# A change to a kernel

A Trainium2 kernel in Tile for eight cores. Each change is traced through the code before it is run; then its result is given, and at the end why.

## The inputs

From the reference program:

~~~python
D_MODEL = 1024
BATCH = 1
SEQ = 1024
DEPTH = 2
DEC_BATCH = 1
DEC_SEQ = 512
PAST_LEN = 128
HEAD_DIM = 64
CONV_WIDTH = D_MODEL // 2
CONV_K = 3
SWA_HEADS = D_MODEL // 128
SWA_KV_HEADS = SWA_HEADS // 4
WINDOW = 128
AX_HEADS = D_MODEL // 128
AX_KV_HEADS = AX_HEADS // 4
DIFF_HEADS = D_MODEL // 256
MEM_HEADS = 4
N_MEM = 256
GRID_W = 64
Q_BLOCK = 128
ROPE_THETA = 10000.0
EPS = 1e-6
NEG = -1e30
SWA_Q = SWA_HEADS * HEAD_DIM
SWA_KV = SWA_KV_HEADS * HEAD_DIM
AX_Q = AX_HEADS * HEAD_DIM
AX_KV = AX_KV_HEADS * HEAD_DIM
DIFF_QK = 2 * DIFF_HEADS * HEAD_DIM
DIFF_V = DIFF_HEADS * 2 * HEAD_DIM
MEM_WIDTH = MEM_HEADS * HEAD_DIM
MIX_WIDTH = CONV_WIDTH + SWA_Q + MEM_WIDTH
EVEN_SPLITS = (CONV_WIDTH, CONV_WIDTH, CONV_WIDTH, SWA_Q, SWA_KV, SWA_KV, MEM_WIDTH, MIX_WIDTH)
ODD_SPLITS = (AX_Q, AX_KV, AX_KV, DIFF_QK, DIFF_QK, DIFF_V, MEM_WIDTH, MIX_WIDTH)
IN_WIDTH = sum(EVEN_SPLITS)
N_EVEN = (DEPTH + 1) // 2
N_ODD = DEPTH // 2
_drawn_inputs = setup_float32
def setup_float32(seed: int = 0) -> dict:
    key = jax.random.key(0)
    ks = jax.random.split(key, 18)
    f32 = jnp.float32
    nrm = lambda k, shp, sc: jax.random.normal(k, shp, f32) * sc
    gain = lambda k, shp: 1.0 + 0.02 * jax.random.normal(k, shp, f32)
    return {
        'x_prompt': nrm(ks[0], (BATCH, SEQ, D_MODEL), 1.0),
        'x_sample': nrm(ks[1], (DEC_BATCH, DEC_SEQ, D_MODEL), 1.0),
        'mem_prompt': nrm(ks[2], (BATCH, N_MEM, D_MODEL), 1.0),
        'mem_sample': nrm(ks[3], (DEC_BATCH, N_MEM, D_MODEL), 1.0),
        'norm_g': gain(ks[4], (DEPTH, D_MODEL)),
        'w_in': nrm(ks[5], (DEPTH, D_MODEL, IN_WIDTH), D_MODEL ** -0.5),
        'w_out': nrm(ks[6], (DEPTH, MIX_WIDTH, D_MODEL), MIX_WIDTH ** -0.5),
        'mem_norm_g': gain(ks[7], (DEPTH, D_MODEL)),
        'w_mem_kv': nrm(ks[8], (DEPTH, D_MODEL, 2 * MEM_WIDTH), D_MODEL ** -0.5),
        'mem_qk_g': gain(ks[9], (DEPTH, 2, HEAD_DIM)),
        'conv_w': nrm(ks[10], (N_EVEN, CONV_K, CONV_WIDTH), CONV_K ** -0.5),
        'swa_qk_g': gain(ks[11], (N_EVEN, 2, HEAD_DIM)),
        'swa_sink': nrm(ks[12], (N_EVEN, SWA_HEADS), 0.5),
        'ax_qk_g': gain(ks[13], (N_ODD, 2, HEAD_DIM)),
        'diff_qk_g': gain(ks[14], (N_ODD, 2, HEAD_DIM)),
        'diff_lambda': nrm(ks[15], (N_ODD, 4, HEAD_DIM), 0.1),
        'diff_subln_g': gain(ks[16], (N_ODD, 2 * HEAD_DIM)),
    }
def setup_float32(seed=0):
    import zlib
    import numpy as np
    out = dict(_drawn_inputs(seed))
    spreads = {}
    factors = {'norm_g': 3.167,
     'mem_norm_g': 8.0,
     'mem_qk_g': 8.0,
     'swa_qk_g': 8.0,
     'swa_sink': 8.0,
     'ax_qk_g': 8.0,
     'diff_qk_g': 8.0,
     'diff_subln_g': 8.0}
    for name, (base, spread) in spreads.items():
        noise = np.random.default_rng([zlib.crc32(name.encode()), seed]).standard_normal(out[name].shape)
        drawn = base * np.exp(spread * noise) if base else spread * noise
        out[name] = __import__('jax').numpy.asarray(drawn.astype(out[name].dtype))
    for name, factor in factors.items():
        out[name] = (out[name] * factor).astype(out[name].dtype)
    return out
def setup_inputs():
    return {k: jnp.asarray(v).astype(jnp.bfloat16) for k, v in setup_float32(0).items()}
~~~

## The kernel

This version passes the check below. Parts that the changes do not touch are left out, as marked.

~~~python
import math
import ml_dtypes
import numpy as np
import concourse.bass as bass
from concourse import mybir, replica_groups as rg
from concourse.libnrt import PhysicalAddress
BF = mybir.dt.bfloat16
HF = mybir.dt.float16
F32 = mybir.dt.float32
AF = mybir.ActivationFunctionType
ALU = mybir.AluOpType
AX = mybir.AxisListType
GROUPS = [list(range(8))]
EPS = 1e-6
# ... lines 15 to 46 left out
        ps = np.arange(64) + 64 * c
# ... lines 48 to 75 left out
def kernel(tc, ins, outs):
    nc = tc.nc
    PE, V, S, G, SY = nc.tensor, nc.vector, nc.scalar, nc.gpsimd, nc.sync
# ... lines 79 to 85 left out
    with ExitStack() as es:
        cst = es.enter_context(tc.tile_pool(name="cst", bufs=1))
        wp = es.enter_context(tc.tile_pool(name="wp", bufs=6))
        wk = es.enter_context(tc.tile_pool(name="wk", bufs=2))
# ... lines 90 to 94 left out
        psS = pses.enter_context(tc.tile_pool(name="psS", bufs=2, space=bass.MemoryType.PSUM))
        psO = pses.enter_context(tc.tile_pool(name="psO", bufs=1, space=bass.MemoryType.PSUM))
        def pA(shape=(128, 512), dt=F32):
            return psA.tile(list(shape), dt, name="pA", tag="pA")
        def pG(shape=(128, 512), dt=F32):
            return psG.tile(list(shape), dt, name="pG", tag="pG")
# ... lines 101 to 118 left out
        S.dma_start(out=GrA[16:32, :], in_=ins["norm_g"][:, :].rearrange("l (k p) -> (l k) p", p=128))
        S.dma_start(out=GrA[32:48, :], in_=ins["mem_norm_g"][:, :].rearrange("l (k p) -> (l k) p", p=128))
# ... lines 121 to 128 left out
        perm1, perm2 = ca[:, 260:388], ca[:, 388:516]
# ... lines 130 to 136 left out
        def loadw(name, l, c0, c1, after=None):
# ... lines 138 to 184 left out
        def pow_neg_half(dst, src, n, rows=slice(0, 128)):
            if n < 3:
                G.tensor_tensor(dst, src, nhalf[rows, 0:n], ALU.pow)
                return
            y = wk.tile([128, 32], F32, name="nw", tag="nw", bufs=4)
            t = wk.tile([128, 32], F32, name="nt", tag="nt", bufs=4)
            yv, tv = y[rows, 0:n], t[rows, 0:n]
            V.tensor_scalar(yv.bitcast(mybir.dt.int32), src.bitcast(mybir.dt.int32), -0.5, 1595932665.0, ALU.mult, ALU.add)
            for it, (c0, c1) in enumerate(((-0.703952253, 0.703952253 * 2.38924456), (-0.5, 1.5))):
                V.tensor_tensor(tv, yv, yv, ALU.mult)
                V.scalar_tensor_tensor(tv, tv, c0, src, ALU.mult, ALU.mult)
                V.scalar_tensor_tensor(dst if it == 1 else yv, tv, c1, yv, ALU.add, ALU.mult)
# ... lines 197 to 218 left out
        ms.enter_context(tc.manual_schedule(engines={mybir.EngineType.DVE, mybir.EngineType.Pool}))
        to = norm_rows(XO, 128, "xo")
# ... lines 221 to 232 left out
        def mm8(ps, lhsT, rhs, n=8):
            for k in range(n):
                PE.matmul(ps, lhsT=lhsT(k), rhs=rhs(k), start=(k == 0), stop=(k == n - 1))
        def rstd_hilo(st, n, rows, a, b, nm_):
            v = wk.tile([128, 32], F32, name="hv", tag="hv", bufs=4)
# ... lines 238 to 245 left out
        def bcast_mm(ps, hi, lo, c0, cn, rows):
            m = 128 // cn
            for g in range(cn):
                for j, t_ in enumerate((hi, lo)):
                    PE.matmul(ps[m * g:m * g + m], lhsT=t_[0:rows, c0 + g:c0 + g + 1].to_broadcast([rows, m]),
                              rhs=ident[0:rows, 0:rows], start=(j == 0), stop=(j == 1))
        rq0 = rope_tab(sl["c196"], sl["s196"], 196, 0, "rq0", early)
        def mm8p(ps, w, j, rhs):
            for k in range(8):
                for g in range(2):
                    PE.matmul(ps[64 * g:64 * g + 64], lhsT=w[:, k, 256 * g + 64 * j:256 * g + 64 * j + 64], rhs=rhs(k),
                              start=(k == 0), stop=(k == 7))
# ... lines 258 to 266 left out
        P0, S0 = slice(1, 129), slice(131, 195)
# ... lines 268 to 274 left out
        def q_gemm(pr):
# ... lines 276 to 278 left out
            qb = early.tile([128, 2, 196], HF, name="qb", tag="qb", bufs=2)
            S.copy(qb[:], ps[:, :, :])
            sq = wk.tile([128, 2, 196], BF, name="sq", tag="sq")
# ... lines 282 to 303 left out
        q0 = q_gemm(0)
# ... lines 305 to 315 left out
        def mq_block(ps, w, base, rhs, n):
            for i in range(2):
                mm8(ps[:, i, :], lambda k: w[:, k, base + 128 * i:base + 128 * i + 128], rhs)
        mqT = [cst.tile([128, 2, 128], HF if l == 0 else BF, name=f"mqT{l}") for l in range(2)]
        mqbd = [cst.tile([128, 2, 128], HF if l == 0 else BF, name=f"mqbd{l}") for l in range(2)]
        def mq_evac(l, ps, st, pc, sc):
            n = ps.shape[2]
            G.memset(mqbd[l][:], 0.0)
            sq = wk.tile([128, 2, 196], BF, name="sq", tag="sq")
            S.activation(sq[:, :, 0:n], ps, AF.Square)
            S.copy(mqT[l][:], ps[:, :, pc])
            for g in range(2):
                h = slice(64 * g, 64 * g + 64)
                V.tensor_copy(mqbd[l][h, :, 64 * g:64 * g + 64], ps[h, :, sc])
            for i in range(2):
                head_stats(st, sq[:, i, 0:n], 16 + 2 * i, pc, sc)
        ps = pG((128, 2, 196))
# ... lines 333 to 335 left out
            v = wk.tile([128, 32], F32, name="hv", tag="hv", bufs=4)
# ... lines 337 to 341 left out
        scl0 = cst.tile([128, 32], F32, name="scl0")
# ... lines 343 to 369 left out
        _, khi, klo = rstd_hilo(kst[:, 0:12], 12, 128, 1.0 / 64, EPS, "k0")
# ... lines 371 to 404 left out
        def evac(dst, src):
            evn[0] += 1
            if evn[0] % 2:
                S.copy(dst, src)
            else:
                V.tensor_copy(dst, src)
        def small(n=4, nm_="sm"):
            return wk.tile([128, n], F32, name=nm_, tag=nm_, bufs=4)
# ... lines 413 to 479 left out
        def mem_v():
            mvp = pG((128, 256))
            for l in range(2):
                mm8(mvp[64 * l:64 * l + 64, :], lambda k: mT[l][:, k, :], lambda k: wm[l][:, k, 256:512])
            S.copy(msend[:, 256:512], mvp[:, :])
            mst = pA((64, 8))
# ... lines 486 to 488 left out
        def mem_send():
            mhi, mlo = mem_rs
            mbc = pA((128, 4, 64))
            for i in range(4):
                bcast_mm(mbc[:, i, :], mhi, mlo, 2 * i, 2, 64)
# ... lines 494 to 499 left out
            for l in range(2):
# ... lines 501 to 504 left out
                if l == 0:
                    wo[0] = cst.tile([128, 10, 1024], BF, name="wo", tag="wo")
                    G.tensor_copy(wo[0][:, :, 0:1], mall[:, 0, 0:10].unsqueeze(2))
# ... lines 508 to 510 left out
        def swa_prompt(u):
            P = wk.tile([128, 4, 384], HF, name="P", tag="P")
            sm, bias = small(4, "sum"), small(4, "bias")
            for jj in range(2):
                j = 2 * u + jj
                sp = [psS.tile([128, 512], F32, name="S", tag="S") for _ in range(2)]
                for g in range(2):
                    PE.matmul(sp[g][:, 0:384], lhsT=qT0[G_[g], j, :], rhs=kT0[G_[g], 0:384], start=True, stop=True)
                softmax_masked([sp[g][:, 0:384] for g in range(2)], P, 384, scl0[:, 2 * j:2 * j + 2], 2 * jj, sl["mp"], nskj[:, j, :], bias, sm)
                yield
            sink_sums(sm, bias, skj[:, 2 * u:2 * u + 2, :])
            D = diags(sm, 4)
            yield
            yield from swa_pv(P, D, [(i, 128 * i, 128) for i in range(3)],
                              lambda O, g: gated(0, slice(4 + 2 * u, 6 + 2 * u), G_[g], O[G_[g], :].rearrange("p (a b c) -> p a b c", a=2, b=2)[:, :, g, :],
                                                 P0, slice(0, 128)))
        def swa_sample():
            P = wk.tile([128, 4, 384], HF, name="P", tag="P")
            sm, bias = small(4, "sum"), small(4, "bias")
            for jj in range(2):
                sp = [psS.tile([128, 512], F32, name="S", tag="S") for _ in range(2)]
                for i in range(2):
                    PE.matmul(sp[i][:, 0:320], lhsT=qbd0[:, 2 * jj + i, :], rhs=kT0[:, 384:704], start=True, stop=True)
                softmax_masked([t[:, 0:320] for t in sp], P, 320, scl0[:, 20 + 2 * jj:22 + 2 * jj], 2 * jj, sl["ms"],
                               nsks[:, 2 * jj:2 * jj + 2], bias, sm)
                yield
            sink_sums(sm, bias, sks[:])
            D = diags(sm, 4)
            yield
            yield from swa_pv(P, D, [(3, 0, 128), (4, 128, 64), (5, 192, 128)],
                              lambda O, g: gated(0, slice(4, 8), G_[g], O[G_[g], :].rearrange("p (a b c) -> p a b c", a=4, b=2)[:, :, g, :],
                                                 S0, slice(128, 192)))
        def swa_pv(P, D, tiles, fin):
            O, PTs = None, []
            for i in range(4):
                if i < 3:
                    vt, a0, n = tiles[i]
                    T = pA((128, 4, 128))
                    for s_ in range(4):
                        PE.matmul(T[0:n, s_, :], lhsT=P[:, s_, a0:a0 + n], rhs=D[:, s_, :], start=True, stop=True)
                    PT = wk.tile([128, 4, 128], HF, name="PT", tag="PT", bufs=3)
                    evac(PT[0:n], T[0:n])
                    PTs.append(PT)
                if i:
                    if O is None:
                        O = psO.tile([128, 512], F32, name="O", tag="O")
                    vt, a0, n = tiles[i - 1]
                    PE.matmul(O[:, :], lhsT=v0[0:n, vt, :], rhs=PTs[i - 1][0:n].rearrange("p a b -> p (a b)"), start=(i == 1), stop=(i == 3))
                if i == 3:
# ... lines 560 to 570 stand in the diff
                for g in range(2):
                    s_ = 2 * t_ + g
                    softmax(sp[g][:, 0:256], P[:, s_, 0:256], 256, scl[:, 16 + s_:17 + s_], s_, nmax, bias, sm)
                yield
            D = diags(sm, 4)
# ... lines 576 to 614 stand in the diff
                              start=(kt == 0), stop=(kt == 1))
            for g in range(2):
                gated(l, slice(8, 10), G_[g], O[G_[g], :, g, :], zq, slice(128, 192))
        wz0c = loadw("w_in", 0, 3584, 3840)
        wgc = loadw("w_in", 0, 512, 1024)
        whc = loadw("w_in", 0, 1024, 1536)
        wgb = loadw("w_in", 0, 0, 512)
        def z0_tiles(tiles, w, paired, c0):
            ps = pG((128, 2, 196))
            for i in range(2):
                c = tiles[i] - c0
                if paired:
                    mm8p(ps[:, i, :], w, c, hr)
                else:
                    mm8(ps[:, i, :], lambda k: w[:, k, 128 * c:128 * c + 128], hr)
                if i == 1:
                    z_tile(0, ps, 196, list(tiles))
                yield
        def conv(u):
            def gemm(w):
                ps = pG((128, 2, 196))
                for i in range(2):
                    t_ = 2 * u + i
                    mm8(ps[:, i, :], lambda k: w[:, k, 128 * t_:128 * t_ + 128], hr)
                    if i == 0:
                        yield
                return ps
            gcp = yield from gemm(wgc)
            gcs = early.tile([128, 2, 196], F32, name="gcs", tag="gcs", bufs=1)
            S.copy(gcs[:], gcp[:])
            yield
            hcp = yield from gemm(whc)
# ... lines 647 to 649 left out
            for i in range(2):
                t_ = 2 * u + i
                S.activation(cv[:, i, 1:195], inner[:, i, 1:195], AF.Copy, scale=gc[52 + t_])
                V.scalar_tensor_tensor(cv[:, i, 1:195], inner[:, i, 0:194], gc[48 + t_], cv[:, i, 1:195], ALU.mult, ALU.add)
                V.scalar_tensor_tensor(cv[:, i, 1:195], inner[:, i, 2:196], gc[56 + t_], cv[:, i, 1:195], ALU.mult, ALU.add)
            yield
            gbp = yield from gemm(wgb)
# ... lines 657 to 659 left out
            V.tensor_tensor(yT[0][:, t2, 0:128], gz[:, :, P0], cv[:, :, P0], ALU.mult)
            V.tensor_tensor(yT[0][:, t2, 128:192], gz[:, :, S0], cv[:, :, S0], ALU.mult)
            yield
        wo = [None, None]
        def load_wo(l):
            w = ins["w_out"]
            if wo[l] is None:
                wo[l] = cst.tile([128, 10, 1024], BF, name="wo", tag="wo")
# ... lines 668 to 675 left out
        def wo0_first(u):
            wo0[u] = ps = pG((128, 2, 192))
# ... lines 678 to 681 left out
        x1T = cst.tile([128, 8, 192], BF, name="x1T")
        hp = cst.tile([128, 8, 192], BF, name="hp")
        sq1 = early.tile([128, 8, 192], BF, name="sq1")
        def fillers():
            mem_k()
            yield
            mem_v()
            yield
            yield from z0_tiles((4, 5), wz0b, True, 4)
            mem_send()
            yield
            yield from z0_tiles((6, 7), wz0b, True, 4)
            yield from z0_tiles((8, 9), wz0c, False, 8)
            yield from z0_tiles((0, 1), wz0a, False, 0)
            yield from z0_tiles((2, 3), wz0a, False, 0)
            yield from conv(0)
            yield from conv(1)
            for u in range(3):
                wo0_first(u)
                yield
# ... lines 702 to 708 stand in the diff
                for _ in range(2 if si < 3 else 1):
                    next(fl, None)
            for st in (d, e, fl):
                for _ in st:
                    pass
        wdk1 = loadw("w_in", 1, 1280, 1792)
        wkv1 = loadw("w_in", 1, 512, 768)
        wdv1 = loadw("w_in", 1, 1792, 2304)
        wmq1 = loadw("w_in", 1, 2304, 2560)
        wz1c = loadw("w_in", 1, 3584, 3840)
        wdq1 = loadw("w_in", 1, 768, 1280)
        for u in range(4):
# ... lines 721 to 730 left out
            S.activation(x1T[:, 2 * u:2 * u + 2, :], ps[:], AF.Copy, scale=0.5)
            for i in range(2):
                f = 2 * u + i
                V.tensor_scalar(hp[:, f, :], x1T[:, f, :], gc[24 + f], None, ALU.mult)
            S.activation(sq1[:, 2 * u:2 * u + 2, :], x1T[:, 2 * u:2 * u + 2, :], AF.Square)
        xst = psO.tile([128, 2], F32, name="xst", tag="O")
# ... lines 737 to 742 left out
        late = es.enter_context(tc.tile_pool(name="late", bufs=1, reuse_waits="tile"))
        yT[1] = late.tile([128, 10, 192], BF, name="yT1")
        zs[1] = late.tile([128, 10, 192], BF, name="zs1")
        ev = cst.tile([128, 2], F32, name="ev")
        V.tensor_scalar(ev[:], xst[:, 0:2], 1.0 / 1024, EPS, ALU.mult, ALU.add)
        rx = cst.tile([128, 2], F32, name="rx")
        pow_neg_half(rx[:], ev[:], 2)
        rxh = cst.tile([128, 2], BF, name="rxh")
        rxl = cst.tile([128, 2], BF, name="rxl")
        V.tensor_copy(rxh[:], rx[:])
        V.tensor_tensor(rxl[:], rx[:], rxh[:], ALU.subtract)
        e1 = cst.tile([128, 2], F32, name="e1")
        e64 = cst.tile([128, 2], F32, name="e64")
        V.tensor_scalar(e1[:], ev[:], EPS, None, ALU.mult)
        V.tensor_scalar(e64[:], ev[:], 64 * EPS, None, ALU.mult)
        rkx = rope_tab(sl["cax"], sl["sax"], 192, 3, "rkx", late)
        rkd = rope_tab(sl["c192"], sl["s192"], 192, 5, "rkd", late)
        hr1 = lambda k: hp[:, k, :]
        ck = late.tile([128, 1536], BF, name="ck")
# ... lines 762 to 764 left out
        one = late.tile([128, 128], BF, name="one")
        G.memset(one[:], 1.0)
        VA, VD = 130, 129
# ... lines 768 to 770 left out
        kvs = late.tile([128, KW], HF, name="kvs")
        vvs = late.tile([128, VWS], HF, name="vvs")
        PP, SS = slice(0, 128), slice(128, 192)
        def rstd_rows(st, a, eps2):
            v = wk.tile([128, 2, 16], F32, name="rv", tag="rv", bufs=2)
            for i in range(2):
                V.tensor_scalar(v[:, i, :], st[:, i, 0:16], a, eps2[:, i:i + 1], ALU.mult, ALU.add)
            r = wk.tile([128, 2, 16], F32, name="rr", tag="rr", bufs=2)
            pow_neg_half(r[:].rearrange("p a b -> p (a b)"), v[:].rearrange("p a b -> p (a b)"), 32)
            hl = wk.tile([128, 2, 2, 16], BF, name="hl", tag="hl", bufs=2)
            V.tensor_copy(hl[:, :, 0, :], r[:])
            V.tensor_tensor(hl[:, :, 1, :], r[:], hl[:, :, 0, :], ALU.subtract)
            tp = pA((32, 192), BF)
            PE.transpose(tp[:, 0:128], hl[:, 0, :, :].rearrange("p a b -> p (a b)"), ident)
            PE.transpose(tp[:, 128:192], hl[0:64, 1, :, :].rearrange("p a b -> p (a b)"), ident[0:64, 0:64])
            sT = wk.tile([32, 192], BF, name="sT", tag="sT", bufs=2)
            S.copy(sT[:], tp[:, :])
            return sT
        def tok_stats(st, sq, t_):
            PE.matmul(st[:, 0, 2 * t_:2 * t_ + 2], lhsT=sq[:, PP], rhs=ind, start=True, stop=True)
            PE.matmul(st[0:64, 1, 2 * t_:2 * t_ + 2], lhsT=sq[:, SS], rhs=ind, start=True, stop=True)
        def rope_raw(raw, m, tabs, pm):
            ab = []
            for i in range(2):
                t = late.tile([128, 2, 192], BF, name=f"rp{i}", tag=f"rp{i}", bufs=2)
                V.tensor_tensor(t[:, 0:m, :], raw, tabs[i][:].unsqueeze(1).to_broadcast([128, m, 192]), ALU.mult)
                ab.append(t)
            rp = pA((128, 2, 192))
            PE.matmul(rp[:, 0:m, :], lhsT=ident, rhs=ab[0][:, 0:m, :], start=True, stop=False)
            PE.matmul(rp[:, 0:m, :], lhsT=pm, rhs=ab[1][:, 0:m, :], start=False, stop=True)
            o_ = late.tile([128, 2, 192], F32, name="rps", tag="rps", bufs=4)
            S.copy(o_[:, 0:m, :], rp[:, 0:m, :])
            return o_
        def rope_scale(dst, rps, m, sT, t0):
            bc = pA((128, 2, 192))
            for i in range(m):
                PE.matmul(bc[:, i, :], lhsT=sel(t0 + i), rhs=sT[:], start=True, stop=True)
            V.tensor_tensor(dst, rps[:, 0:m, :], bc[:, 0:m, :], ALU.mult)
        kstat = psO.tile([128, 2, 16], F32, name="kstat", tag="O")
        V.memset(kstat[:], 64.0)
        kb1 = late.tile([128, 5, 192], BF, name="kb1")
        krs = []
        for grp in ((0,), (1, 2), (3, 4)):
            ps = pG((128, 2, 192))
            m = len(grp)
            for i, t_ in enumerate(grp):
                if t_ == 0:
                    mm8(ps[:, i, :], lambda k: wkv1[:, k, 0:128], hr1)
                else:
                    mm8(ps[:, i, :], lambda k: wdk1[:, k, 128 * (t_ - 1):128 * t_], hr1)
            t0 = grp[0]
            S.copy(kb1[:, t0:t0 + m, :], ps[:, 0:m, :])
            sq = wk.tile([128, 2, 196], BF, name="sq", tag="sq")
            S.activation(sq[:, 0:m, 0:192], ps[:, 0:m, :], AF.Square)
            for i, t_ in enumerate(grp):
                tok_stats(kstat, sq[:, i, 0:192], t_)
            krs.append(rope_raw(kb1[:, t0:t0 + m, :], m, rkx if t0 == 0 else rkd, perm2 if t0 == 0 else perm1))
        ksT = rstd_rows(kstat, 1.0 / 64, e1)
# ... lines 829 to 831 left out
        ps = pG()
        for k in range(8):
            PE.matmul(ps[:, 0:128], lhsT=hp[:, k, 0:128], rhs=wkv1[:, k, 128:256], start=(k == 0), stop=(k == 7))
        for k in range(8):
            PE.matmul(ps[:, 128:512], lhsT=hp[:, k, 0:128], rhs=wdv1[:, k, 0:384], start=(k == 0), stop=(k == 7))
        S.activation(vp[:, 0:VA].rearrange("p (g d) -> p g d", d=65)[:, :, 0:64], ps[:, 0:128].rearrange("p (g d) -> p g d", d=64),
                     AF.Copy, scale=rx[:, 0:1])
        S.activation(vp[:, VA:VA + 3 * VD].rearrange("p (g d) -> p g d", d=VD)[:, :, 0:128],
                     ps[:, 128:512].rearrange("p (g d) -> p g d", d=128), AF.Copy, scale=rx[:, 0:1])
        ps = pG()
        for k in range(8):
            PE.matmul(ps[:, 0:128], lhsT=hp[:, k, 0:128], rhs=wdv1[:, k, 384:512], start=(k == 0), stop=(k == 7))
        S.activation(vp[:, VA + 3 * VD:VA + 3 * VD + 128], ps[:, 0:128], AF.Copy, scale=rx[:, 0:1])
        ps = pG((128, 320))
        for k in range(8):
            PE.matmul(ps[0:64, 0:128], lhsT=hp[:, k, 128:192], rhs=wkv1[:, k, 128:256], start=(k == 0), stop=(k == 7))
        for k in range(8):
            PE.matmul(ps[0:64, 128:320], lhsT=hp[:, k, 128:192], rhs=wdv1[:, k, 0:192], start=(k == 0), stop=(k == 7))
        for k in range(8):
            PE.matmul(ps[64:128, 0:320], lhsT=hp[:, k, 128:192], rhs=wdv1[:, k, 192:512], start=(k == 0), stop=(k == 7))
        S.activation(vvs[:, VW:VWS], ps[:, 0:320], AF.Copy, scale=rx[:, 1:2])
        kd = kvs[:, 0:960].rearrange("p (t n) -> p t n", n=192)
        for i, (t0, m) in enumerate(((0, 1), (1, 2), (3, 2))):
            rope_scale(kd[:, t0:t0 + m, :], krs[i], m, ksT, t0)
        kva = late.tile([128, 8, KW], HF, name="kva")
        vva = late.tile([128, 8, VWS], HF, name="vva")
# ... lines 858 to 861 left out
        wq1 = loadw("w_in", 1, 0, 512)
# ... lines 863 to 879 left out
        for t_ in range(5):
            G.tensor_copy(KS[:, t_, :, :], kva[:, :, 192 * t_ + 128:192 * t_ + 192])
        KSf = KS[:].rearrange("p t r n -> p t (r n)")
        wo[1] = cst.tile([128, 10, 1024], BF, name="wo", tag="wo")
        G.tensor_copy(wo[1][:, :, 0:1], kva[:, 0, 0:10].unsqueeze(2))
        load_wo(1)
        qst1 = psO.tile([128, 2, 2, 16], F32, name="qst1", tag="O")
        V.memset(qst1[:], 64.0)
# ... lines 888 to 911 stand in the diff
                if t_ < 4:
                    mm8p(ps[:, i, :], wz1a, t_, hzr)
# ... lines 914 to 950 stand in the diff
            V.tensor_tensor_reduce(lj[:], lamv[:, 128 * i:128 * i + 64], lamv[:, 128 * i + 64:128 * i + 128], 1.0, 0.0,
                                   ALU.mult, ALU.add, l2[:, i:i + 1])
        le = cst.tile([128, 2], F32, name="le")
        S.activation(le[:], l2[:], AF.Exp)
        nlam = cst.tile([128, 1], F32, name="nlam")
        V.tensor_tensor(nlam[:], le[:, 1:2], le[:, 0:1], ALU.subtract)
        V.tensor_scalar(nlam[:], nlam[:], -LAMBDA_INIT, None, ALU.add)
        gsub = cst.tile([128, 1], F32, name="gsub")
        V.tensor_scalar(gsub[:], gc[10], 1.0 - LAMBDA_INIT, None, ALU.mult)
        pses.close()
        psM = es.enter_context(tc.tile_pool(name="psM", bufs=2, space=bass.MemoryType.PSUM, reuse_waits="tile"))
        psB = es.enter_context(tc.tile_pool(name="psB", bufs=4, space=bass.MemoryType.PSUM, reuse_waits="tile"))
        psP = es.enter_context(tc.tile_pool(name="psP", bufs=2, space=bass.MemoryType.PSUM, reuse_waits="tile"))
        def pB(shape=(128, 512), dt=F32):
            return psB.tile(list(shape), dt, name="pB", tag="pB")
        zng = [late.tile([128, 128], BF, name=f"ng{i}") for i in range(4)]
# ... lines 967 to 969 left out
        def neg_rows(nm, n, dup):
            if n == 4:
                src = late.tile([128, 128], BF, name="ng", tag="ng4", bufs=2)
# ... lines 973 to 980 left out
            tp = pB((128, 128), BF)
# ... lines 982 to 985 left out
        def max_half(tq, ktile, hf, nm, cols):
            sp = [psM.tile([128, 512], F32, name="M", tag="M") for _ in range(2)]
            for g in range(2):
                PE.matmul(sp[g][:, :], lhsT=qh[G_[g], tq, PP],
                          rhs=kva[G_[g], 4 * hf:4 * hf + 4, 192 * ktile:192 * ktile + 128], start=True, stop=True)
            for g in range(2):
                rmax(nm[:, hf, cols[g]:cols[g] + 1], sp[g][:, :])
# ... lines 993 to 995 left out
        def max_smp(tq, ktile, nm, col):
            sp = psM.tile([128, 512], F32, name="M", tag="M")
            PE.matmul(sp[:, :], lhsT=qbd1[:, tq, :], rhs=KSf[:, ktile, :], start=True, stop=True)
            rmax(nm[:, col:col + 1], sp[:, :])
        def small2(n, nm_):
            return wk.tile([128, n], F32, name=nm_, tag=nm_, bufs=3)
        def ptile():
            return late.tile([128, 2, 512], HF, name="PX", tag="PX", bufs=3)
        class Ax:
            def __init__(self, smp):
                self.smp = smp
                if smp:
                    self.nm = small2(4, "nms")
                    self.tasks = [lambda j=j: max_smp(j, 0, self.nm, j) for j in range(4)]
                    self.steps, self.n, self.tok = 2, 64, SS
                else:
                    self.nm = wk.tile([128, 2, 8], F32, name="nma", tag="nma", bufs=1)
                    self.tasks = [lambda j=j, hf=hf: max_half(j, 0, hf, self.nm, (j, 4 + j)) for j in range(4) for hf in range(2)]
                    self.steps, self.n, self.tok = 8, 128, PP
            def prep(self):
                n = self.n
                tp = neg_rows(self.nm[:, 0:4] if self.smp else max_join(self.nm), 4, self.smp)
                self.nb = nb = late.tile([128, 4, n], BF, name=f"nb{n}")
                if self.smp:
                    for g in range(2):
                        V.tensor_tensor(nb[G_[g]], tp[G_[g], 64 * g:64 * g + 64].unsqueeze(1).to_broadcast([64, 4, 64]),
                                        blk4[G_[g], :, 0:64], ALU.mult)
                else:
                    V.tensor_tensor(nb[:], tp[:, :].unsqueeze(1).to_broadcast([128, 4, 128]), blk4, ALU.mult)
            def T(self, i):
                PT, nb = ptile(), self.nb
                if self.smp:
                    T = [pB((128, 2, 256)), pB((128, 2, 256))]
# ... lines 1029 to 1038 left out
                else:
                    T = [pB(), pB()]
# ... lines 1041 to 1047 left out
            def PV(self, i, PT):
                if i == 0:
                    self.O = [psP.tile([128, 4, 65], F32, name="Oa", tag="O") for _ in range(2)]
                O = self.O
                if self.smp:
                    for u in range(2):
                        kt = 2 * i + u
                        for g in range(2):
                            for j in range(4):
                                PE.matmul(O[g][0:64, j, :], lhsT=PT[:, g, 256 * u + 64 * j:256 * u + 64 * j + 64],
                                          rhs=VS[:, kt, 65 * g:65 * g + 65], start=(kt == 0 and j == 0), stop=(kt == 3 and j == 3))
                else:
                    for g in range(2):
                        for j in range(4):
                            PE.matmul(O[g][:, j, :], lhsT=PT[:, g, 128 * j:128 * j + 128], rhs=vva[:, i, 65 * g:65 + 65 * g],
                                      start=(i == 0 and j == 0), stop=(i == 7 and j == 3))
                if i == self.steps - 1:
                    n = self.n
                    self.on = on = late.tile([128, 4, 2, 64], BF, name="on", tag="on", bufs=2)
                    for g in range(2):
                        r = small2(4, "axr")
                        V.reciprocal(r[0:n, :], O[g][0:n, :, 64])
                        V.tensor_tensor(on[0:n, :, g, :], O[g][0:n, :, 0:64], r[0:n, :].unsqueeze(2).to_broadcast([n, 4, 64]), ALU.mult)
            def fin(self):
                n = self.n
                tp = pB((128, 4, n), BF)
# ... lines 1074 to 1076 left out
        ob = [late.tile([128, 4, 128], BF, name=f"ob{b}") for b in range(2)]
        class Diff:
            def __init__(self, h, smp):
# ... lines 1080 to 1084 left out
                else:
                    self.steps = 2
                    self.nm = wk.tile([128, 2, 2], F32, name=f"nmd{h}", tag=f"nmd{h}", bufs=1)
                    self.tasks = [lambda hf=hf: max_half(4 + h, 1 + h, hf, self.nm, (0, 1)) for hf in range(2)]
            def prep(self):
                tp = neg_rows(self.nm[:, 0:1] if self.smp else max_join(self.nm), 1, self.smp)
                self.nT = wk.tile([128, 128], BF, name="nT", tag="nT", bufs=4)
                S.copy(self.nT[:], tp[:, :])
            def T(self, c):
                h, nT = self.h, self.nT
                PT = ptile()
                T = [pB((128, 4, 128)), pB((128, 4, 128))]
                w = 64 if self.smp else 128
                Tv = [t[:, :, :].rearrange("p a b -> p (a b)")[:, 0:4 * w].rearrange("p (a b) -> p a b", a=4) for t in T]
                for a in range(2):
                    src = nT[G_[a], w * a:w * a + w] if self.smp else nT[G_[a], :]
                    PE.matmul(Tv[a], lhsT=one[G_[a], :], rhs=src.unsqueeze(1).to_broadcast([64, 4, w]), start=True, stop=False)
                for i in range(4):
                    for a in range(2):
                        if self.smp:
                            kk, qq = KSf[G_[a], 1 + h, 128 * i:128 * i + 128], qh[G_[a], 4 + h, SS]
                        else:
                            kk, qq = kva[G_[a], 4 * c + i, 192 * (1 + h):192 * (1 + h) + 128], qh[G_[a], 4 + h, PP]
                        PE.matmul(Tv[a][:, i, :], lhsT=kk, rhs=qq, start=False, stop=(i == 3))
                for a in range(2):
                    S.activation(PT[:, a, 0:4 * w], Tv[a].rearrange("p a b -> p (a b)"), AF.Exp)
                return PT
            def PV(self, c, PT):
                h = self.h
                if c == 0:
                    self.O = psP.tile([128, 2, VD], F32, name="Od", tag="O")
                O = self.O
                if self.smp:
                    for a in range(2):
                        for i in range(4):
                            PE.matmul(O[0:64, a, :], lhsT=PT[:, a, 64 * i:64 * i + 64], rhs=VS[:, i, VA + VD * h:VA + VD * h + VD],
                                      start=(i == 0 and a == 0), stop=(i == 3 and a == 1))
                    self.out(1, O, 64)
                    return
                for a in range(2):
                    for i in range(4):
                        kt = 4 * c + i
                        PE.matmul(O[:, a, :], lhsT=PT[:, a, 128 * i:128 * i + 128],
                                  rhs=vva[:, kt, VA + VD * h:VA + VD * h + VD],
                                  start=(kt == 0 and a == 0), stop=(kt == 7 and a == 1))
                if c == 1:
                    self.out(0, O, 128)
            def out(self, b, O, n):
                r = small2(2, "dfr")
# ... lines 1134 to 1140 stand in the diff
                S.activation(junk[0:n, :], d[0:n, :], AF.Square, accum_out=ss[0:n, :])
                vv, rr = small2(1, "dv"), small2(1, "dr")
                G.tensor_scalar(vv[0:n, :], ss[0:n, :], 1.0 / 128, EPS, ALU.mult, ALU.add)
                pow_neg_half(rr[0:n, :], vv[0:n, :], 1, slice(0, n))
                G.tensor_scalar(ob[b][0:n, self.h, :], d[0:n, :], rr[0:n, 0:1], None, ALU.mult)
            def fin(self):
                h = self.h
                n, t_ = (64, SS) if self.smp else (128, PP)
                tp = pB((128, 128), BF)
                PE.transpose(tp[:, 0:n], ob[int(self.smp)][0:n, h, :], ident[0:n, 0:n])
                V.scalar_tensor_tensor(yT[1][:, 4 + h, t_], tp[:, 0:n], gsub[:, 0:1], zs[1][:, 4 + h, t_], ALU.mult, ALU.mult)
        os_ = late.tile([128, 1536], BF, name="os")
        o0, o1 = outs
        oall = [None] * 3
        def wo_smp():
            ps = pB()
            for n in range(2):
                for i, k in enumerate(KO):
                    PE.matmul(ps[G_[n], :], lhsT=yT[1][:, k, SS], rhs=wo[1][:, k, 512 * n:512 * n + 512], start=(i == 0), stop=False)
                for f in range(4):
                    PE.matmul(ps[G_[n], 128 * f:128 * f + 128], lhsT=x1T[:, 4 * n + f, SS], rhs=ident2, start=False, stop=(f == 3))
            S.activation(os_[:, 1024:1536], ps[:, :], AF.Copy, scale=0.5)
        def wo_prompt(n, ks, first, last):
            if first:
                wops[n] = psM.tile([128, 512], F32, name="M", tag="M")
                for f in range(4):
                    PE.matmul(wops[n][:, 128 * f:128 * f + 128], lhsT=x1T[:, 4 * n + f, PP], rhs=ident2, start=(f == 0), stop=False)
            for i, k in enumerate(ks):
                PE.matmul(wops[n][:, :], lhsT=yT[1][:, k, PP], rhs=wo[1][:, k, 512 * n:512 * n + 512], start=False,
                          stop=(last and i == len(ks) - 1))
            if last:
                S.activation(os_[:, 512 * n:512 * n + 512], wops[n][:, :], AF.Copy, scale=0.5)
        def to_root(pieces):
            for i in pieces:
                oall[i] = wp.tile([128, 8, 512], BF, name="w", tag="w")
            with tc.collective(replica_groups=GROUPS, shared_outs=[oall[i][:] for i in pieces], sems=len(pieces)) as cc:
                for j, i in enumerate(pieces):
                    for arm in tc.SwitchCoreId([mybir.EngineType.Pool]):
# ... lines 1179 to 1183 left out
                                      pid=root.pnc, routing_id=root.rid, dma_engine_mask=masks[r])
                        if r == 0:
                            cc.wait_inc(cc.sems[j], sum(m_.bit_count() for m_ in masks), acquire=[oall[i][:]])
        KO = [8, 9, 4, 5, 6, 7, 0, 1, 2, 3]
        wops = [None, None]
        units = [Diff(0, False), Diff(0, True), Diff(1, True), Diff(2, True), Diff(3, True), Ax(True),
                 Diff(1, False), Diff(2, False), Diff(3, False), Ax(False)]
        tsteps = [(u, i) for u in units for i in range(u.steps)]
# ... lines 1192 to 1197 stand in the diff
                    tasks[done][1]()
                    done += 1
            def need(ui):
                return sum(len(u.tasks) for u in units[:ui + 1])
            for si, (u, i) in enumerate(tsteps):
                ui = units.index(u)
                if si == 0:
                    run_tasks(2)
                    z1_pair(2, pB)
# ... lines 1207 to 1209 left out
                if fins and fins[0][0] <= si:
                    fins.pop(0)[1].fin()
                PT = u.T(i)
                if si in (1, 3, 5):
                    z1_pair({1: 3, 3: 0, 5: 1}[si], pB)
                if si == 12:
                    wo_smp()
                if ui == 9 and i in (2, 4, 6):
                    if i < 6:
                        wo_prompt(i // 2 - 1, [8, 9, 4, 5], True, False)
                    else:
# ... lines 1221 to 1226 stand in the diff
                if pend:
                    pu, pi, pp = pend.pop(0)
                    pu.PV(pi, pp)
# ... lines 1230 to 1235 stand in the diff
            for _, u in fins:
                u.fin()
        for n in range(2):
            wo_prompt(n, [0, 1, 2, 3], False, True)
        to_root((2, 0, 1))
        with tc.If(pid == 0):
            for n in range(2):
                SY.dma_start(out=o1[0, :, 512 * n:512 * n + 512].rearrange("(r p) c -> p r c", r=8), in_=oall[2][G_[n]])
            for i in range(2):
                SY.dma_start(out=o0[0, :, 512 * i:512 * i + 512].rearrange("(r p) c -> p r c", r=8), in_=oall[i][:])
~~~

## The check

Each version is built for the chip and then run in the instruction-level simulator with its race detector on. The run must end, and the outputs must be finite and agree with the reference within bounds. A version can fail by a data race, a semaphore race, a deadlock, NaN or inf, wrong values, a read of memory that it has not written, or a refusal by the build. The simulator fills memory that was never written with NaN and refuses most reads of bytes that still belong to an earlier tile. Tile gives a tile its slot at its first write; tiles of one tag take their slots in the order in which the code first writes them, while other ready work may be reordered; a deadlock over slots is found when the kernel is built.

## Change 1, to the kernel above

~~~diff
--- before.py
+++ after.py
@@ -560,11 +560,11 @@
                     for g in range(2):
                         fin(O, g)
                 yield
-        def mem_prompt(l, scl, zp):
+        def mem_prompt(l, scl, zp, pools):
             P = wk.tile([128, 4, 384], HF, name="P", tag="P")
             nmax, sm, bias = small(4, "nmax"), small(4, "sum"), small(4, "bias")
             for t_ in range(2):
-                sp = [psS.tile([128, 512], F32, name="S", tag="S") for _ in range(2)]
+                sp = [pools[0]() for _ in range(2)]
                 for g in range(2):
                     PE.matmul(sp[g][:, 0:256], lhsT=mqT[l][G_[g], t_, :],
                               rhs=mall[G_[g], :, l * 128 + t_ * 64:l * 128 + t_ * 64 + 32], start=True, stop=True)
@@ -576,39 +576,39 @@
             yield
             PTs = []
             for kt in range(2):
-                T = pA((128, 4, 128))
+                T = pools[1]((128, 4, 128))
                 for s_ in range(4):
                     PE.matmul(T[:, s_, :], lhsT=P[:, s_, 128 * kt:128 * kt + 128], rhs=D[:, s_, :], start=True, stop=True)
                 PT = wk.tile([128, 4, 128], HF, name="PT", tag="PT", bufs=3)
-                evac(PT[:], T[:])
+                (evac if l == 0 else S.copy)(PT[:], T[:])
                 PTs.append(PT)
                 yield
-            O = psO.tile([128, 2, 2, 128], F32, name="O", tag="O")
+            O = pools[2]([128, 2, 2, 128])
             for t_ in range(2):
                 for kt in range(2):
                     PE.matmul(O[:, t_, :, :], lhsT=MV[:, l, 0, kt, 128 * t_:128 * t_ + 128], rhs=PTs[kt][:, 2 * t_:2 * t_ + 2, :],
                               start=(kt == 0), stop=(kt == 1))
             for g in range(2):
                 gated(l, slice(8, 10), G_[g], O[G_[g], :, g, :], zp, slice(0, 128))
-        def mem_sample(l, scl, zq):
+        def mem_sample(l, scl, zq, pools):
             P = wk.tile([128, 4, 384], HF, name="P", tag="P")
             nmax, sm, bias = small(4, "nmax"), small(4, "sum"), small(4, "bias")
             for t_ in range(2):
-                sp = psS.tile([128, 512], F32, name="S", tag="S")
+                sp = pools[0]()
                 PE.matmul(sp[:, 0:256], lhsT=mqbd[l][:, t_, :],
                           rhs=mall[:, :, l * 128 + t_ * 64 + 32:l * 128 + t_ * 64 + 64], start=True, stop=True)
                 softmax(sp[:, 0:256], P[:, t_, 0:256], 256, scl[:, 28 + t_:29 + t_], t_, nmax, bias, sm)
             yield
             D = diags(sm, 2)
             yield
-            T = pA((128, 2, 2, 128))
+            T = pools[1]((128, 2, 2, 128))
             for kt in range(2):
                 for s_ in range(2):
                     PE.matmul(T[:, kt, s_, :], lhsT=P[:, s_, 128 * kt:128 * kt + 128], rhs=D[:, s_, :], start=True, stop=True)
             PT = wk.tile([128, 4, 128], HF, name="PT", tag="PT", bufs=3)
-            evac(PT[:], T[:].rearrange("p a b c -> p (a b) c"))
-            yield
-            O = psO.tile([128, 2, 2, 64], F32, name="O", tag="O")
+            (evac if l == 0 else S.copy)(PT[:], T[:].rearrange("p a b c -> p (a b) c"))
+            yield
+            O = pools[2]([128, 2, 2, 64])
             for t_ in range(2):
                 for kt in range(2):
                     PE.matmul(O[:, t_, :, :], lhsT=MV[:, l, 1, kt, 128 * t_:128 * t_ + 128], rhs=PT[:, 2 * kt + t_, :],
@@ -702,7 +702,8 @@
         with tc.manual_schedule(engines={mybir.EngineType.PE}):
             fl = fillers()
             a, b, c = swa_prompt(0), swa_prompt(1), swa_sample()
-            d, e = mem_prompt(0, scl0, P0), mem_sample(0, scl0, S0)
+            pools = (lambda: psS.tile([128, 512], F32, name="S", tag="S"), pA, lambda sh: psO.tile(sh, F32, name="O", tag="O"))
+            d, e = mem_prompt(0, scl0, P0, pools), mem_sample(0, scl0, S0, pools)
             order = [a, a, b, b] + [a] * 5 + [c, c] + [b] * 5 + [d, d] + [c, d, c, c, c, e, c, d, d, e, d, e, e]
             for si, st in enumerate(order):
                 next(st, None)
@@ -888,24 +889,11 @@
         qh = late.tile([128, 8, 192], HF, name="qh")
         qbd1 = late.tile([128, 8, 128], HF, name="qbd1")
         G.memset(qbd1[:], 0.0)
-        rb = pA((128, 192))
-        bcast_mm(rb[:, 0:128], rxh, rxl, 0, 1, 128)
-        bcast_mm(rb[:, 128:192], rxh, rxl, 1, 1, 64)
-        hz = late.tile([128, 8, 192], HF, name="hz")
-        for u in range(2):
-            V.tensor_tensor(hz[:, 4 * u:4 * u + 4, :], hp[:, 4 * u:4 * u + 4, :], rb[:, :].unsqueeze(1).to_broadcast([128, 4, 192]), ALU.mult)
-        ps = pG((128, 2, 192))
-        mq_block(ps, wmq1, 0, hr1, 192)
-        mst1 = pA((128, 32))
-        V.memset(mst1[:], 1.0)
-        mq_evac(1, ps, mst1, PP, SS)
-        scl1 = cst.tile([128, 32], F32, name="scl1")
-        v = wk.tile([128, 32], F32, name="hv", tag="hv", bufs=4)
-        V.tensor_scalar(v[:, 0:20], mst1[:, 0:20], e64[:, 0:1], None, ALU.add)
-        V.tensor_scalar(v[:, 20:32], mst1[:, 20:32], e64[:, 1:2], None, ALU.add)
-        pow_neg_half(scl1[:], v[:], 32)
         hzr = lambda k: hz[:, k, :]
         def z1_pair(u, pool=pG):
+            for _ in z1_halves(u, pool):
+                pass
+        def z1_halves(u, pool=pG):
             ps = pool((128, 2, 192))
             for i in range(2):
                 t_ = 2 * u + i
@@ -914,37 +902,74 @@
                 else:
                     wz, c = (wz1b, t_ - 4) if t_ < 8 else (wz1c, t_ - 8)
                     mm8(ps[:, i, :], lambda k: wz[:, k, 128 * c:128 * c + 128], hzr)
+                if i == 0:
+                    yield
             z_tile(1, ps, 192, [2 * u, 2 * u + 1])
-        z1_pair(4)
-        for _ in mem_prompt(1, scl1, PP):
-            pass
-        for _ in mem_sample(1, scl1, SS):
-            pass
+            yield
+        hz = late.tile([128, 8, 192], HF, name="hz")
         rqd = rope_tab(sl["c192"], sl["s192"], 192, 4, "rqd", late)
         rqx = rope_tab(sl["cax"], sl["sax"], 192, 2, "rqx", late)
-        for hf in (1, 0):
-            qraw = []
+        qps, qraw = {}, {}
+        def q1_halves(pr):
+            ps = pG((128, 2, 192))
+            for i in range(2):
+                t_ = 2 * pr + i
+                if t_ < 4:
+                    mm8p(ps[:, i, :], wq1, t_, hr1)
+                else:
+                    mm8(ps[:, i, :], lambda k: wdq1[:, k, 128 * (t_ - 4):128 * (t_ - 3)], hr1)
+                if i == 0:
+                    yield
+            qb = late.tile([128, 2, 192], BF, name="qb1", tag="qb1", bufs=2)
+            S.copy(qb[:], ps[:, :, :])
+            sq = wk.tile([128, 2, 196], BF, name="sq", tag="sq")
+            S.activation(sq[:, :, 0:192], ps[:, :, :], AF.Square)
+            qps[pr] = qb, sq
+            yield
+        def q1_post(pr):
+            qb, sq = qps[pr]
+            for i in range(2):
+                tok_stats(qst1[:, pr // 2, :, :], sq[:, i, 0:192], 2 * pr + i)
+            qraw[pr] = rope_raw(qb[:], 2, rqx if pr < 2 else rqd, perm2 if pr < 2 else perm1)
+        def q1_scale(hf, qsT):
             for pr in (2 * hf, 2 * hf + 1):
-                ps = pG((128, 2, 192))
-                for i in range(2):
-                    t_ = 2 * pr + i
-                    if t_ < 4:
-                        mm8p(ps[:, i, :], wq1, t_, hr1)
-                    else:
-                        mm8(ps[:, i, :], lambda k: wdq1[:, k, 128 * (t_ - 4):128 * (t_ - 3)], hr1)
-                qb = late.tile([128, 2, 192], BF, name="qb1", tag="qb1", bufs=2)
-                S.copy(qb[:], ps[:, :, :])
-                sq = wk.tile([128, 2, 196], BF, name="sq", tag="sq")
-                S.activation(sq[:, :, 0:192], ps[:, :, :], AF.Square)
-                for i in range(2):
-                    tok_stats(qst1[:, hf, :, :], sq[:, i, 0:192], 2 * pr + i)
-                qraw.append(rope_raw(qb[:], 2, rqx if pr < 2 else rqd, perm2 if pr < 2 else perm1))
-            qsT = rstd_rows(qst1[:, hf, :, :], 1.0, e64)
-            for i in range(2):
-                pr = 2 * hf + i
-                rope_scale(qh[:, 2 * pr:2 * pr + 2, :], qraw[i], 2, qsT, 2 * pr)
+                rope_scale(qh[:, 2 * pr:2 * pr + 2, :], qraw[pr], 2, qsT, 2 * pr)
             for g in range(2):
                 G.tensor_copy(qbd1[G_[g], 4 * hf:4 * hf + 4, 64 * g:64 * g + 64], qh[G_[g], 4 * hf:4 * hf + 4, SS])
+        with tc.manual_schedule(engines={mybir.EngineType.PE}):
+            rb = pA((128, 192))
+            bcast_mm(rb[:, 0:128], rxh, rxl, 0, 1, 128)
+            bcast_mm(rb[:, 128:192], rxh, rxl, 1, 1, 64)
+            for u in range(2):
+                V.tensor_tensor(hz[:, 4 * u:4 * u + 4, :], hp[:, 4 * u:4 * u + 4, :], rb[:, :].unsqueeze(1).to_broadcast([128, 4, 192]), ALU.mult)
+            for pr in (2, 3):
+                for _ in q1_halves(pr):
+                    pass
+            q1_post(2)
+            ps = pG((128, 2, 192))
+            mq_block(ps, wmq1, 0, hr1, 192)
+            q1_post(3)
+            z4 = z1_halves(4)
+            next(z4)
+            mst1 = pA((128, 32))
+            V.memset(mst1[:], 1.0)
+            mq_evac(1, ps, mst1, PP, SS)
+            scl1 = cst.tile([128, 32], F32, name="scl1")
+            v = wk.tile([128, 32], F32, name="hv", tag="hv", bufs=4)
+            V.tensor_scalar(v[:, 0:20], mst1[:, 0:20], e64[:, 0:1], None, ALU.add)
+            V.tensor_scalar(v[:, 20:32], mst1[:, 20:32], e64[:, 1:2], None, ALU.add)
+            next(z4)
+            q0 = q1_halves(0)
+            next(q0)
+            qsT = rstd_rows(qst1[:, 1, :, :], 1.0, e64)
+            next(q0)
+            q1_scale(1, qsT)
+            pow_neg_half(scl1[:], v[:], 32)
+            for _ in q1_halves(1):
+                pass
+            q1_post(0)
+            q1_post(1)
+            q1_scale(0, rstd_rows(qst1[:, 0, :, :], 1.0, e64))
         lj = wk.tile([128, 64], F32, name="lj", tag="lj")
         l2 = cst.tile([128, 2], F32, name="l2")
         for i in range(2):
@@ -1134,7 +1159,7 @@
                 V.reciprocal(r[0:n, :], O[0:n, :, 128])
                 V.tensor_tensor(r[0:n, 1:2], r[0:n, 1:2], nlam[0:n, :], ALU.mult)
                 d = late.tile([128, 128], F32, name="dd", tag="dd", bufs=2)
-                V.tensor_scalar(d[0:n, :], O[0:n, 0, 0:128], r[0:n, 0:1], None, ALU.mult)
+                S.activation(d[0:n, :], O[0:n, 0, 0:128], AF.Copy, scale=r[0:n, 0:1])
                 V.scalar_tensor_tensor(d[0:n, :], O[0:n, 1, 0:128], r[0:n, 1:2], d[0:n, :], ALU.mult, ALU.add)
                 junk = late.tile([128, 128], BF, name="jk", tag="jk", bufs=2)
                 ss = small2(1, "dss")
@@ -1192,6 +1217,11 @@
         tasks = [(ui, t) for ui, u in enumerate(units) for t in u.tasks]
         with tc.manual_schedule(engines={mybir.EngineType.PE}):
             done, pend, fins = 0, [], []
+            pools = (lambda: psM.tile([128, 512], F32, name="M", tag="M"), pB, lambda sh: psP.tile(sh, F32, name="Om", tag="O"))
+            def mem1():
+                yield from mem_prompt(1, scl1, PP, pools)
+                yield from mem_sample(1, scl1, SS, pools)
+            mem = mem1()
             def run_tasks(upto):
                 nonlocal done
                 while done < min(upto, len(tasks)):
@@ -1221,6 +1251,7 @@
                         for n in range(2):
                             wo_prompt(n, [6, 7], False, False)
                 run_tasks(min(done + 1, 2 + (24 * (si + 1)) // 13))
+                next(mem, None)
                 if i == u.steps - 1 and ui + 1 < len(units):
                     run_tasks(need(ui + 1))
                     units[ui + 1].prep()
@@ -1230,6 +1261,7 @@
                     if pi == pu.steps - 1:
                         fins.append((si + 3, pu))
                 pend.append((u, i, PT))
+            assert next(mem, 0) == 0
             pu, pi, pp = pend.pop(0)
             pu.PV(pi, pp)
             fins.append((0, pu))
~~~

### Trace

1. Hunks in order.
 - `mem_prompt` and `mem_sample` take `pools`: scores from `pools[0]`, transposed P from `pools[1]`, output from `pools[2]`. The PT copy for l == 1 becomes `S.copy`.
 - Layer 0 builds `pools` from psS, pA and psO, tags "S", "pA", "O".
 - Layer 1: the q, z and memory-query preparation is rewritten, with generators (`z1_halves`, `q1_halves`) and plain functions (`q1_post`, `q1_scale`), under a PE manual schedule. The two layer-1 memory attention calls are removed there.
 - `Diff.out`: one V `tensor_scalar` becomes an `S.activation` Copy with a per-partition scale, writing `d` (F32, SBUF).
 - Last phase: `pools` = psM tag "M" (2 bufs), pB (4 bufs), psP tag "O" (2 bufs). `mem1()` is advanced once per step by `next(mem, None)`, and an assert follows the loop.

2. Layer 0. `pools[0]` makes the same `psS.tile([128, 512], ..., tag="S")`, `pA` is passed unchanged, and `psO.tile(sh, ..., tag="O")` is called with the old shapes. `evac if l == 0` keeps the alternation. The order list advances d six times (5 yields and the end) and e four times (3 yields and the end). Nothing moves here.

3. `S.activation(d[0:n, :], O[0:n, 0, 0:128], AF.Copy, scale=r[0:n, 0:1])`: ScalarE may read PSUM and write SBUF, and a [P,1] scale is a legal operand. `r` is written by `V.reciprocal(r[0:n, :], ...)` over both columns; the V multiply then rewrites only column 1. Tile tracks r and d, so the following V instruction waits for d. Legal and numerically the same.

4. Rewritten preparation. `hz` is written by V from `rb` before the first `hzr` read in `z1_halves(4)`. Do the two `sq` slots (wk bufs=2) suffice? `q1_halves(2)` and `(3)` take two; `mq_evac` takes a third after `q1_post(2)` and `q1_post(3)` have issued the reads of both. `qb1` (2 bufs): pairs 2 and 3 are read by `rope_raw` before pairs 0 and 1 write. `rps` has 4 bufs for four q pairs, and the k tiles are consumed by `rope_scale` earlier in the code. `qst1[:, 1]` is filled by posts 2 and 3 before `rstd_rows(qst1[:, 1, ...])`, and `[:, 0]` by posts 0 and 1. `v` columns 0:32 are both written before `pow_neg_half(scl1[:], v[:], 32)`. psG's buffer count is left out; the order has the memory-query tile and the first z tile open together, then z4 closes before q0 starts. These reads each have a writer ahead of them.

5. Generator length. `mem_prompt` yields at t_=0, t_=1, after diags, at kt=0 and kt=1: five. It then runs O and `gated` with no yield and falls into `mem_sample`, which yields after scores, after diags and after PT: three. So `mem` has 8 yields; call 6 writes the prompt O, and call 9 writes the sample O and ends. With one call per step, call 6 is at si=5 and call 9 at si=8. The assert passes, since an exhausted generator returns the default 0.

6. Step numbering. `Diff(0, False)` has `self.steps = 2`: si 0,1. A sample Diff's step count is left out, but its `PV` covers all four tiles with start and stop in one call and returns after `self.out(1, O, 64)`, and its `T` covers all four tiles of `KSf`; that is one step each: si 2,3,4,5. `Ax(True)` has `self.steps, self.n, self.tok = 2, 64, SS`: si 6,7. `Diff(1, False)` is si 8,9, and so on.

7. Order inside a step: `u.T(i)`, `run_tasks`, `next(mem, None)`, prep, then `if pend:` `pu.PV(pi, pp)`, then `pend.append((u, i, PT))`. PV therefore lags by one step and comes after the mem call of its step.

8. psM under mem. Calls 1, 2 and 6 each take two "M" tiles and consume them by the softmax instructions in the same call; maxima tiles are likewise consumed in their task. `wops` holds M tiles only from ui=9, i=2, at si=16, well after si=8. No hold crosses another request there.

9. `wo_smp()` at si=12 reads `yT[1][:, 8:10, SS]`, written by `gated` in call 9 at si=8. `wo_prompt` with k = 8, 9 comes at si=16, after call 6. The order of consumers is satisfied.

10. psP, tag "O", 2 slots. At si=5 the mem prompt O is requested: Diff(0,False) finished its PV at si=2, and D0s and D1s finished at si=3 and 4, all with V and S readers already issued. The slot becomes free; si=5 closes.

11. si=7: PV(Ax(True), 0) executes `self.O = [psP.tile([128, 4, 65], ..., tag="O") for _ in range(2)]` and writes both with kt 0 and 1. Both psP slots are now occupied, and the accumulation is not finished: `stop=(kt == 3 and j == 3)` and the reciprocal and multiply reading O run only when `i == self.steps - 1`, i = 1.

12. si=8: call 9 runs first: `O = pools[2]([128, 2, 2, 64])` is a third "O" tile, first written by `PE.matmul(O[:, t_, :, :], lhsT=MV[:, l, 1, kt, ...])`. Could a slot be free? No: PV(Ax(True), 1), with kt 2 and 3 into Oa, is called later in this same step, and its reads by V are the last accesses to Oa. Could PE issue PV 1 ahead of the mem matmul? The loop lies in `with tc.manual_schedule(engines={mybir.EngineType.PE})`, which keeps PE in written order. The mem matmul waits for Oa's release, the release waits for V, V waits for PV 1, and PV 1 stands behind the mem matmul on PE. That is a cycle. The eight banks are psM 2 + psB 4 + psP 2, so no bank is spare for a third psP slot.

13. Ranking: the cycle does not depend on timing; it is fixed by the code order and found while slots are assigned at build. It precedes anything seen in a run. The preparation rewrite and the ScalarE change show no fault. The forecast is a deadlock over psP's tag "O" at si=8.

Verdict before the run: it deadlocks (chance of passing: 4 in 100).

### Result

The version deadlocked.

~~~text
concourse.bass_interp.DeadlockException: Deadlock detected!
Tile Om_2772 (needed by I-2773, InstMatmult from kernel.py::614) is waiting for a slot of tag 'O' of pool 'psP' (bufs=2); all of that tag's slots are held by Oa_2724, Oa_2725.
If the tiles on a line above must be live at the same time, raise bufs= for their tag or give some of them another tag.
Core 0, ins I-2774, InstMatmult from kernel.py::614 deadlocked waiting for instruction I-2773, InstMatmult from kernel.py::614 to start in instruction I-2774
Core 0, ins I-2775, InstMatmult from kernel.py::614 deadlocked waiting for instruction I-2774, InstMatmult from kernel.py::614 to start in instruction I-2775
Core 0, ins I-2777, InstTensorTensor from kernel.py::510 deadlocked waiting for instruction I-2774, InstMatmult from kernel.py::614 to complete in instruction I-2777
Core 0, ins I-2777, InstTensorTensor from kernel.py::510 deadlocked waiting for instruction I-2776, InstMatmult from kernel.py::614 to complete in instruction I-2777
Core 0, ins I-2778, InstTensorTensor from kernel.py::510 deadlocked waiting for instruction I-2777, InstTensorTensor from kernel.py::510 to start in instruction I-2778
Core 0, ins I-2779, InstMatmult from kernel.py::1082 deadlocked waiting for instructio
~~~

## Trying a fix

Step 12 found it: Om_2772 is the sample O, first written at line 614; Oa_2724 and Oa_2725 hold psP's two slots, and their remaining PV, line 1082 (I-2779), stands behind it on PE. Moving `next(mem, None)` after PV lets call 9 follow both tiles' last reads.

~~~diff
--- before.py
+++ after.py
@@ -1252,5 +1252,4 @@
                             wo_prompt(n, [6, 7], False, False)
                 run_tasks(min(done + 1, 2 + (24 * (si + 1)) // 13))
-                next(mem, None)
                 if i == u.steps - 1 and ui + 1 < len(units):
                     run_tasks(need(ui + 1))
@@ -1261,4 +1260,5 @@
                     if pi == pu.steps - 1:
                         fins.append((si + 3, pu))
+                next(mem, None)
                 pend.append((u, i, PT))
             assert next(mem, 0) == 0
~~~

Call 6 still comes at si=5, now after a finished sample Diff's PV, so its O is read before Ax(True) takes both slots at si=7. Call 9 follows PV(Ax(True), 1) at si=8; Diff(1, False) takes the other slot at si=9. No psM or pB tile stays open across the moved call, and both wo_smp and wo_prompt still come later. The remaining risk is a fault in the rewritten preparation or in left-out lines, which the build stop hid. Chance of passing: 86 in 100.

The patched version passed the check.

The run confirms that the version passes with `next(mem, None)` behind the PV block; the patched version was not run on a chip. The patch cures the fault. It gives up having each call's matmuls ahead of the lagged PV in PE's written order. By the code, one extra call before si=7 with `next(mem, None)` left in its old place would avoid this cycle too, since it puts the sample O ahead of both `Oa` tiles; that was not run. The step numbers of the forecast and of the try rest on step 6's inference of one step per sample Diff, whose count is left out.

## Why change 1 failed

The rule comes from the code and the message: a tile waits for a slot at its first write, and under `tc.manual_schedule` PE keeps written order, so no slot can come free through a matmul written behind the waiting one. Before the change the layer-1 memory attention ran ahead of the psP phase, with its O in psO. Only Diff and Ax took psP slots then.

On a chip. The build stops while the instructions are being ordered, so no program exists and nothing reaches a chip.

The trace in hindsight. The forecast was right. Steps 11 and 12 decided it and hold, resting on the call count of step 5 and the numbering of step 6. Step 6 inferred one step per sample Diff from `PV` and `T`, since the count is left out; the named holders agree with it. Step 4 left psG's buffer count open; the patched version keeps that preparation unchanged and passed, so the doubt closes for the check. No second fault showed.

To carry over. When a generator that allocates from a shared PSUM tag is interleaved with a software pipeline under a PE manual schedule, number its calls against the pipeline's steps. At each allocation, list which slots of the tag can be released only after a PE instruction written later, such as the last matmul of an open accumulation. If those are all of its slots and PE's next instruction is the first write of the new tile, the build deadlocks.
